# A change to a kernel

A Trainium2 kernel in raw Bass. Each change is traced through the code before it is run; then its result is given, and at the end why.

## The inputs

From the reference program:

~~~python
D_MODEL = 1024
BATCH = 1
SEQ = 256
DEPTH = 2
GRID_W = 64
CTX_LEN = 256
EPS = 1e-6
N_MOD = 6
HEAD_DIM = 64
N_Q_HEADS = 8
N_KV_HEADS = 2
Q_PER_KV = N_Q_HEADS // N_KV_HEADS
WINDOW = 128
ATTN_BLOCK = 128
BAND = 3 * ATTN_BLOCK
ROPE_BASE = 10000.0
FNET_GROUPS = 4
FNET_GROUP_DIM = 128
FNET_WIDTH = FNET_GROUPS * FNET_GROUP_DIM
HYENA_WIDTH = 512
HYENA_ORDER = 2
SHORT_CONV = 3
FILTER_EMB = 33
FILTER_BANDS = (FILTER_EMB - 1) // 2
FILTER_HIDDEN = 64
DECAY_TARGET = 1e-2
FAST_DECAY_PCT = 0.3
SLOW_DECAY_PCT = 1.5
ATTN_WIDTH = N_Q_HEADS * HEAD_DIM
KV_WIDTH = N_KV_HEADS * HEAD_DIM
N_BRANCHES = 3
Q_OFF = 0
K_OFF = Q_OFF + ATTN_WIDTH
V_OFF = K_OFF + KV_WIDTH
F_OFF = V_OFF + KV_WIDTH
H_OFF = F_OFF + FNET_WIDTH
G_OFF = H_OFF + (HYENA_ORDER + 1) * HYENA_WIDTH
IN_WIDTH = G_OFF + N_BRANCHES * D_MODEL
N_EXPERTS = 16
N_GROUPS = 4
EXPERTS_PER_GROUP = N_EXPERTS // N_GROUPS
TOP_K = 2
EXPERT_FF = 1024
EXPERT_BLOCK = 128
~~~

The reference program's inputs, by name, type and shape:

~~~text
x: float32 [1, 256, 1024]
c: float32 [1, 1024]
ctx: float32 [1, 256, 1024]
c_ctx: float32 [1024]
w_mod: float32 [2, 1024, 6144]
b_mod: float32 [2, 6144]
norm_mix: float32 [2, 1024]
norm_ffn: float32 [2, 1024]
w_in: float32 [2, 1024, 5888]
attn_sink: float32 [2, 8]
conv_w: float32 [2, 3, 1536]
conv_b: float32 [2, 1536]
filt_w1: float32 [2, 33, 64]
filt_b1: float32 [2, 64]
filt_freq: float32 [2, 64]
filt_w2: float32 [2, 64, 64]
filt_b2: float32 [2, 64]
filt_w3: float32 [2, 64, 2048]
hyena_bias: float32 [2, 2, 512]
w_branch_attn: float32 [2, 512, 1024]
w_branch_fnet: float32 [2, 512, 1024]
w_branch_hyena: float32 [2, 512, 1024]
w_out: float32 [2, 1024, 1024]
w_router: float32 [1024, 16]
b_router: float32 [16]
w_exp_gate: float32 [2, 16, 1024, 1024]
w_exp_up: float32 [2, 16, 1024, 1024]
w_exp_down: float32 [2, 16, 1024, 1024]
norm_final: float32 [1024]
~~~

## The kernel

This version passes the check below. Parts that the changes do not touch are left out, as marked.

~~~python
from contextlib import ExitStack
import numpy as np
import concourse.bass as bass
from concourse import mybir
F32 = mybir.dt.float32
F32R = mybir.dt.float32r
I32 = mybir.dt.int32
ALU = mybir.AluOpType
ACT = mybir.ActivationFunctionType
AX = mybir.AxisListType
P = 128
D = 1024
KB = D // P
SEQ = 256
DEPTH = 2
# ... lines 16 to 18 left out
NE = 16
# ... lines 20 to 22 left out
SLOT = KB * CH
HALF = SLOT // 2
# ... lines 25 to 31 stand in the diff
W_OFF = {"q": 0, "kv": 512, "f": 768, "v": 1280, "x1": 1792, "x2": 2304, "ga": 2816, "gf": 3840, "gh": 4864}
# ... lines 33 to 45 left out
C_EXP = C_MASK + 2 * 512
C_END = C_EXP + 64
K_ID, K_TRI, K_ONE = 0, 128, 256
K_DFT = 384
K_HY = K_DFT + 2 * 4 * P
K_ROPE = K_HY + 2 * 4 * P
K_MASK = K_ROPE + 2 * 4 * HD
K_EXP = K_MASK + 2 * 512
K_END = K_EXP + 64
# ... lines 55 to 59 left out
def early_blocks(l):
    return [tb for tb in tokens_of(l) if l + 1 == DEPTH or tb in tokens_of(l + 1)]
GOT_EARLY = [1, 3]
GOT_LATE = [2, 3]
def first_chunk(l):
    T = tokens_of(l)
    out = [("row", 0), ("row", 1)] if l == 0 else [("row", 0)]
    for tb in T:
        out.append(("v", tb))
        if l and tb + 1 in T:
            out.append(("row", tb + 1))
# ... lines 71 to 82 left out
def plan_jobs(l):
    T = tokens_of(l)
    S = list(range(len(T) // 2))
    out = []
    def job(who, *name):
        out.append((name, who))
    for step in first_chunk(l):
        if step[0] == "row":
            for half in range(2):
                job("dve", "hT", l, 0, step[1], half)
        else:
            job("act", "in", l, "v", step[1])
    for c in ("x1", "x2"):
        for tb in T:
            job("act", "in", l, c, tb)
        for tb in late_rows(l) if c == "x2" else ():
            for half in range(2):
                job("dve", "hT", l, 0, tb, half)
    for tb in T:
        job("act", "in", l, "q", tb)
    for tb in range(4):
        job("act", "in", l, "kv", tb)
    for tb in T:
        job("act", "in", l, "f", tb)
    for tb in range(4):
        job("act", "kT", l, tb)
    for tb in T:
# ... lines 110 to 135 left out
    for tb in T:
# ... lines 137 to 144 left out
    for tb in T:
# ... lines 146 to 160 left out
def filter_jobs(l, g):
    taps = [[("f3", l, o, sign, tt) for sign in (1, 0) for tt in range(2)] for o in range(2)]
    spec = [[("fk", l, o, b) for b in range(4)] for o in range(2)]
    for o in range(2):
        spec[o].insert(spread_at(l), ("fr", l, o))
    return [[("fl", l, 1)], [("fl", l, 2)], taps[0], taps[1], [("fn", l, 0)], spec[0], [("fn", l, 1)], spec[1]][g]
def spread_at(l):
    return 3 if l else 0
def filter_taker(name):
    return "act" if name[0] == "fr" else "dve"
FILTER_STEPS = 8
GROUPS = [(l, part) for l in range(DEPTH) for part in range(3)]
SCALE_ROWS = [(2, 3), (), (0, 1)]
BIAS_LOADS = [4 + len(SCALE_ROWS[part]) for _, part in GROUPS]
UNITS_BEFORE = [0, KB, 5 * KB, 6 * KB]
# ... lines 176 to 187 left out
ADDED = {}
# ... lines 189 to 195 stand in the diff
    held = np.concatenate([t[:P], t[:P - 1:-1]])
    def by_block(a):
        return a.reshape(2, P, -1).transpose(1, 0, 2).reshape(P, -1)
    const = np.zeros((P, K_END), np.float32)
# ... lines 200 to 220 left out
    const[:, K_EXP:K_END] = np.tile(np.arange(NE), 4)[None]
# ... lines 222 to 224 left out
def hybrid_kernel(nc, A, out):
    jobs = [(("fc",), "dve")]
    for kind, *what in OPENING:
# ... lines 228 to 234 stand in the diff
    taker = dict(jobs)
# ... lines 236 to 261 left out
        for key, _, _ in mix[n_mix:until]:
# ... lines 263 to 272 left out
    with ctx:
        def sb(name, shape, dt=F32):
            return ctx.enter_context(nc.sbuf_tensor(name, shape, dt))
        def sem(name):
            return ctx.enter_context(nc.semaphore(name))
        bank = [ctx.enter_context(nc.psum_tensor(f"bank{i}", [P, 512], F32)) for i in range(8)]
# ... lines 279 to 285 left out
        work = sb("work", [P, 8192])
        mixed_at = -(-nc.sbuf_base // 32) * 32
        mixed = sb("mixed", [P, 7168])
        const = sb("const", [P, K_END])
# ... lines 290 to 300 left out
        def lent(a, n):
            return ring[:, M + a:M + a + n]
        z = lent(0, 6144).rearrange("p (t c n) -> p t c n", t=4, c=3)
        hT_flat = hT[:, :, :].rearrange("p k n -> p (k n)")
# ... lines 305 to 312 left out
        made_spectra = [spectra, mixed[:, 0:4096].rearrange("p (o b n) -> p o b n", o=2, b=4)]
        hstages = [lent(at, 1024).rearrange("p (i n) -> p i n", i=2) for at in (6144, 4096)]
# ... lines 315 to 327 stand in the diff
        zero_i = mixed[:, 2240:2240 + ROWS_PER_PART].bitcast(I32)
        zeros = mixed[0:4, 5632:5632 + 3 * HY]
        scale_shift = work[:, 0:4096].rearrange("p (s j n) -> p s j n", s=2, j=2)
        A_bc, B_bc = scale_shift[:, :, 0, :], scale_shift[:, :, 1, :]
# ... lines 332 to 334 left out
        hrow = work[:, 6144:8192].rearrange("p (i n) -> p i n", i=2)
# ... lines 336 to 362 left out
        place = [mixed[:, at:at + 512].rearrange("p (t n) -> p t n", t=4) for at in (0, 3072)]
        slot_no = mixed[:, 512:640]
# ... lines 365 to 371 stand in the diff
        w_hi = parts("w_hi", [P, N_SPLIT, HALF], ring_at + 4 * M)
# ... lines 373 to 415 left out
# ... lines 416 to 421 stand in the diff
        hp_dram = nc.dram_tensor("hp_dram", (DEPTH * 2, 2 * HALF_ROWS, 3 * HY), F32, kind="Internal").ap()
        ys_dram = nc.dram_tensor("ys_dram", (P * NE, D), F32, kind="Internal").ap()
        ys_over = [nc.dram_tensor(f"ys_over{l}", (P * NE * OVER_BLOCKS[l], D), F32, kind="Internal").ap()
                   for l in range(DEPTH)]
        h2_of = [nc.dram_tensor(f"h2_dram{l}", (P * len(tokens_of(l)), D), F32, kind="Internal").ap() for l in range(DEPTH)]
        row_tok_of = [nc.dram_tensor(f"row_tok{l}", (P * ROWS_PER_PART, 1), I32, kind="Internal").ap()
# ... lines 428 to 434 stand in the diff
# ... lines 435 to 441 left out
        mm_done = sem("mm_done")
# ... lines 443 to 449 left out
        ab_loaded = sem("ab_loaded")
# ... lines 451 to 456 left out
        filt_loaded = [sem(f"filt_loaded{i}") for i in range(DEPTH)]
# ... lines 458 to 475 left out
        ab_second = sem("ab_second")
        hid_ready = sem("hid_ready")
# ... lines 478 to 506 left out
        w_used = sem("w_used")
# ... lines 508 to 516 left out
        combined = sem("combined")
# ... lines 518 to 529 left out
        ctx.enter_context(nc.allow_non_contiguous_dma(reason="small vectors laid along the partitions"))
# ... lines 531 to 537 stand in the diff
            if g == 1:
                return lent(11264, CH), lent(11264 + CH, CH)
# ... lines 540 to 577 left out
        def ready_at(e, p):
            if isinstance(e, int):
                p = p - 8 if e == NE else p
                return (PER_EXPERT * e - 4 if e else 0) + p + 1
            return e * PER_EXPERT + (p - 3)
# ... lines 583 to 589 left out
            return 8 if isinstance(e, int) and e == 0 else PER_EXPERT
# ... lines 591 to 598 stand in the diff
                    (decay[l], A["k_decay"].rearrange("p (i n) -> p i n", i=3)[:, 0:2, :]))
        @block.sync
        def _(sp):
            owner = [None] * N_RAW
            def wait_place(i):
                if owner[i] is not None:
                    sp.wait_ge(owner[i][0], owner[i][1])
            def conv_weights(l, c):
                if c == 2:
                    sp.wait_ge(conv_done, 3 * T_BEFORE[l] + len(tokens_of(l)))
                w, loaded = conv_w[c % 2], convw_loaded[c % 2]
                sp.dma_start(w[:, 0:3, :], A["conv_w"][l, :, c * HY:(c + 1) * HY].partition_broadcast(P)).then_inc(loaded, 16)
                sp.dma_start(w[:, 3, :], A["conv_b"][l, c * HY:(c + 1) * HY].partition_broadcast(P)).then_inc(loaded, 16)
            def conv_rows(l, c, s):
                i = 3 * T_BEFORE[l] + c * len(tokens_of(l)) + 2 * s
                for b in range(2):
                    sp.wait_ge(hp_stored[b], 32 * (i // 2 + 1))
                for tt in range(2):
                    if i >= 2:
                        sp.wait_ge(conv_done, i - 1)
                    if late_rows(l) and c == 0 and tt == 1:
                        sp.wait_ge(rows_ready, ROWS_AT[l, 0] + 4)
                    for j in range(3):
                        r = tt * HALF_ROWS + j
# ... lines 623 to 628 stand in the diff
                sp.dma_start(to, w).then_inc(taps_loaded[0], 16)
            for u in range(KB):
                dst, loaded, _ = unit_at(u)
                sp.dma_start(dst, unit_src(u)).then_inc(loaded, 16)
                if u == 2:
                    sp.dma_start(const[:, 0:K_HY], const_rows[:, 0:K_HY]).then_inc(const_loaded, 16)
            owner[3] = (unit_used, 1)
            n = 0
            for l in range(DEPTH):
                until = layer_start[l + 1] if l + 1 < DEPTH else len(mix)
                while n < until:
                    key, src, last = mix[n]
                    s = slot_at[key][0]
                    if key[0] == "b":
                        dst = ring[:, s * SLOT:(s + 1) * SLOT].rearrange("p (k n) -> p k n", k=4)
                    else:
                        dst = slot(s, src.shape[-1])
                    k2 = dst.shape[1] // 2
                    for half in range(2):
                        wait_place(2 * s + half)
                        part = slice(half * k2, (half + 1) * k2)
                        if key[0] == "b" and key[2] == 0:
                            for g in range(NKV):
                                heads = src[:, 2 * k2 * g + half * k2:2 * k2 * g + (half + 1) * k2, :]
                                sp.dma_start(dst[g * HD:(g + 1) * HD, part, :], heads).then_inc(slot_loaded[2 * s + half], 16)
                        else:
                            sp.dma_start(dst[:, part, :], src[:, part, :]).then_inc(slot_loaded[2 * s + half], 16)
# ... lines 656 to 659 left out
                    if key[0] == "in":
                        seqs = range(len(tokens_of(l)) // 2)
                        if key[2] == "x1":
                            sp.wait_ge(mm_done, DONE[("hT", l, 0, 0, 0)])
                            if l == 0:
# ... lines 665 to 670 stand in the diff
                            if not late_rows(l):
# ... lines 672 to 731 left out
        def _(pool):
            def rows_of(l, j):
                return mod_dram[l, :, j, :].partition_broadcast(P)
# ... lines 735 to 758 left out
            def load_unit(u):
                dst, loaded, _ = unit_at(u)
# ... lines 761 to 781 left out
            pool.dma_start(x[:, 2:4, :], A["ctx"][0].rearrange("(t p) n -> p t n", p=P)).then_inc(x_loaded, 16)
            store_group(0)
            pool.wait_ge(mod_stored, 64)
            for seq, loaded in ((0, ab_loaded), (1, ab_second)):
                pool.dma_start(A_bc[:, seq, :], mod_dram[0, seq, 1, :].partition_broadcast(P)).then_inc(loaded, 16)
                pool.dma_start(B_bc[:, seq, :], mod_dram[0, seq, 0, :].partition_broadcast(P)).then_inc(loaded, 16)
# ... lines 788 to 792 left out
            def store_spectra(l):
                for o in range(2):
# ... lines 795 to 801 stand in the diff
                Lb = NE * l
                pool.wait_ge(mm_done, DONE[("hT", l, 0, 3, 1)])
                pool.dma_start(four_d[:, 0:2 * P], A["k_four"][:, 1024:1280]).then_inc(four_loaded, 16)
                pool.dma_start(four, four_rows).then_inc(four_loaded, 16)
                pool.wait_ge(conv_done, 3 * (T_BEFORE[l] + len(T)))
# ... lines 807 to 883 left out
                for e in range(2, NE + 2 if l + 1 < DEPTH else NE + 1):
                    if e < NE:
                        pool.wait_ge(xt_mm, 2 * (Lb + e - 1))
                        pool.indirect_dma_start(xs[:, e % 2, :], None, h2_of[l][:, :],
# ... lines 888 to 897 stand in the diff
                def gather_end(done):
# ... lines 899 to 965 left out
                if l + 1 == DEPTH:
                    nc.gpsimd.tensor_tensor(pace, pace, pace, ALU.subtract).then_inc(got_ready, 1)
                    pool.wait_ge(got_ready, GOT_EARLY[l])
                    pool.wait_ge(ys_took, 2 * (Lb + NE))
                if l + 1 < DEPTH:
                    for b in range(2):
# ... lines 972 to 979 stand in the diff
# ... lines 980 to 983 left out
            pool.dma_start(final_w, A["norm_final"].partition_broadcast(P)).then_inc(final_loaded, 16)
            pool.wait_ge(final_loaded, 16)
        @block.scalar
        def _(act):
# ... lines 988 to 993 left out
            act.dma_start(c_raw[:, 0, :], A["c"].rearrange("o (p k) -> p (o k)", p=P)).then_inc(c_loaded, 16)
            act.dma_start(c_raw[:, 1, :], A["c_ctx"].rearrange("(p k) -> p k", p=P)).then_inc(c_loaded, 16)
            act.dma_start(frow_id, A["k_const"][0:3 * DEPTH, C_ID:C_ID + 3 * DEPTH]).then_inc(fcol_loaded, 16)
# ... lines 997 to 1002 stand in the diff
                                 ACT.Silu).then_inc(c_ready, 1)
            def squares(ph, tbs, ready):
                for k, tb in enumerate(tbs):
                    ready(k)
                    dump = [hrow[:, i, :] for i in range(2)]
                    if k >= len(dump):
                        act.wait_ge(squared, SQUARES[ph] + k + 1 - len(dump))
                    nc.scalar.activation(dump[k % len(dump)], x[:, tb, :], ACT.Square,
                                         accum_out=stat[:, 0, k:k + 1]).then_inc(squared, 1)
            def square_of(ph, k, tb, out):
                nc.scalar.activation(out, x[:, tb, :], ACT.Square, accum_out=stat[:, 0, k:k + 1]).then_inc(squared, 1)
            def root(ph, at, nt, n=0):
                act.wait_ge(var_ready, ROOTS[ph] + n + 1)
                nc.scalar.activation(stat[:, 2, at:at + nt], stat[:, 1, at:at + nt], ACT.Sqrt).then_inc(root_ready, 1)
            def split_high(key):
                c = SPLIT_NO[key]
                s, v = slot_at[key]
                for q in range(4):
                    act.wait_ge(slot_loaded[2 * s + q // 2], v)
                    if c == 0:
                        act.wait_ge(unit_used, KB)
                    elif key[0] == "o" and key[2] == 1:
                        T = tokens_of(key[1])
                        act.wait_ge(dve_took, TAKEN[("b", key[1], 2, q // 2, T[min(2 * (q % 2) + 1, len(T) - 1)])])
                    else:
                        if q < 3:
                            act.wait_ge(split_used, 3 * (c - 1) + q + 1)
                        else:
                            act.wait_ge(mm_done, DONE[SPLIT[c - 1][1]])
                    cols, n = quarter(key, q)
                    nc.scalar.activation(high_of(key, q)[:, 0:n], ring[:, cols], ACT.Copy).then_inc(split_hi, 1)
                    yield
# ... lines 1035 to 1048 left out
            def weigh(l, tbs, v):
                act.wait_ge(got_ready, v)
                for tb in tbs:
                    k = tokens_of(l).index(tb)
                    act.wait_ge(got_loaded[k], 32 * (l + 1))
                    nc.scalar.activation(got_a[:, k, :], got_a[:, k, :], ACT.Copy, scale=w_tok[:, 0, k:k + 1])\
                        .then_inc(scaled, 1)
            def filter_step(l, g):
                if g < 2:
                    rows = slice(0, 64 if g == 0 else P)
                    act.wait_ge(sin_in, 2 * l + g + 1)
                    nc.scalar.activation(hid[l][rows, 2 + g, :], hid[l][rows, 0, :], ACT.Sin).then_inc(sin_out, 1)
                if g in (2, 3):
                    o = g - 2
                    for sign in (1, 0):
                        for tt in range(2):
                            act.wait_ge(dve_took, TAKEN[("f3", l, o, sign, tt)])
                            nc.scalar.activation(filt_abs[l][o][sign][:, tt, :], filt_pm[l][o][:, sign, tt, :], ACT.Abs)\
                                .then_inc(diff_abs, 1)
                if g in (5, 7):
                    o = g // 7
                    b = take(("fr", l, o))
                    nc.scalar.activation(rnorm[l][o], b[:, :], ACT.Copy).then_inc(act_took, 1)
            for kind, *what in OPENING:
                if kind == "filter":
                    filter_step(*what)
                    if what == [0, 5]:
                        squares(0, range(4), lambda k: act.wait_ge(x_loaded, 32))
# ... lines 1077 to 1080 left out
            for l in range(DEPTH):
                T = tokens_of(l)
                Lb = NE * l
                def rows_high(tb):
                    for half in range(2):
                        high_parts(l, tb, half, ("hT", l, 0, tb, half), hT_high)
                for tb in T:
                    rows_high(tb)
                if late_rows(l):
                    weigh(l - 1, late_rows(l), GOT_LATE[l - 1])
                def late_square(tb):
                    act.wait_ge(combined, T_BEFORE[l - 1] + tb + 1)
                    square_of(2 * l, tb, tb, got_a[:, tb, :])
# ... lines 1094 to 1097 left out
                for c, name in enumerate(("v", "x1", "x2")):
                    ahead = split_high(("in", l, ("x1", "x2", "q")[c]))
# ... lines 1100 to 1120 left out
                    for _ in ahead:
# ... lines 1122 to 1128 stand in the diff
                ahead = split_high(("in", l, "kv"))
# ... lines 1130 to 1140 left out
                ahead = split_high(("in", l, "f"))
# ... lines 1142 to 1149 left out
                ahead = split_high(("g", l, 0, 0))
# ... lines 1151 to 1332 left out
                expert(NE - 2, 0)
# ... lines 1334 to 1342 stand in the diff
                with act.If(busiest > P):
                    with act.Fori(0, OVER_BLOCKS[l] * NE) as k:
# ... lines 1345 to 1354 left out
                        for half in range(2):
                            t = nc.scalar.activation(over_hT[:, 4 * half:4 * half + 4, :],
                                                     bank[6 + half][:, :].rearrange("p (k n) -> p k n", k=4), ACT.Copy)
                        t.then_inc(o["he"], 1)
# ... lines 1359 to 1373 stand in the diff
                square_of(4, k, k, hrow[:, k, :])
                root(4, k, 1, k)
        @block.vector
        def _(dve):
# ... lines 1378 to 1405 left out
            def add_unit(l, br, kind, q):
# ... lines 1407 to 1410 left out
                src, loaded, v = unit_at(u)
# ... lines 1412 to 1423 left out
                    ins.then_inc(unit_added, 1)
# ... lines 1425 to 1432 stand in the diff
# ... lines 1433 to 1440 left out
                if n:
                    link(nc.vector.memset(hid[l][64:P, 3, 0:1], 0.0))
                    nc.vector.tensor_scalar(hid[l][:, 2, :], hid[l][:, 3, :], side, None, ALU.mult).then_inc(hid_ready, 1)
            def taps(l, o):
                pm = filt_pm[l][o]
                dve.wait_ge(taps_loaded[l], 48)
                for sign in (1, 0):
                    for tt in range(2):
                        b = take(("f3", l, o, sign, tt))
                        TT(pm[:, sign, tt, :], b[:, :], decay[l][:, tt, :], ALU.mult).then_inc(dve_took, 1)
                        yield
                sizes = filt_abs[l][o]
                for tt in range(2):
                    dve.wait_ge(diff_abs, 8 * l + 4 * o + 2 + tt + 1)
                    TT(sizes[1][:, tt, :], sizes[0][:, tt, :], sizes[1][:, tt, :], ALU.max).then_inc(abs_ready, 1)
# ... lines 1456 to 1465 left out
            def tap_spectra(l, o, beside=()):
                dve.wait_ge(act_took, TAKEN[("fr", l, o)])
                for k in range(4):
                    b = take(("fk", l, o, k))
                    TT(made_spectra[l][:, o, k, :], b[:, :], rnorm[l][o], ALU.mult).then_inc(dve_took, 1)
                    dve.wait_ge(dve_took, took[0])
                    for _ in beside:
                        break
            def filter_step(l, g):
                if g < 2:
                    hidden_layer(l, g)
                elif g in (2, 3):
                    for _ in taps(l, g - 2):
                        pass
                elif g in (4, 6):
                    tap_norm(l, g // 6)
                else:
                    tap_spectra(l, g // 7)
            def inverse_rms(ph, at, nt, n=0):
                cols = slice(at, at + nt)
                s0, s1, s2, s3, s4 = (stat[:, i, cols] for i in range(5))
                dve.wait_ge(squared, SQUARES[ph] + at + nt)
                nc.vector.tensor_scalar(s1, s0, 1.0 / D, EPS, ALU.mult, ALU.add).then_inc(var_ready, 1)
                dve.wait_ge(root_ready, ROOTS[ph] + n + 1)
                link(nc.vector.reciprocal(s3, s2))
                link(TT(s4, s3, s3, ALU.mult))
                link(TT(s4, s4, s1, ALU.mult))
                link(nc.vector.tensor_scalar(s4, s4, -0.5, 1.5, ALU.mult, ALU.add))
                link(TT(s3, s3, s4, ALU.mult))
# ... lines 1495 to 1534 left out
            def first_norm(l, low=()):
                ph = 2 * l
                dve.wait_ge(ab_loaded, 32 * (ph + 1))
                T = tokens_of(l)
                for tb in T:
                    if tb >= 2:
                        dve.wait_ge(mm_done, DONE[("hT", l, 0, tb - 2, 1)])
                    if l == 0 and tb == 2:
# ... lines 1543 to 1548 stand in the diff
                        low_rows(l, tb - 1)
                        for _ in low:
# ... lines 1551 to 1557 stand in the diff
                    modulated(hrow[:, tb % 2, :], tb, tb)
            def add_last(l, k, tb):
                for n in range(2):
                    dve.wait_ge(last_placed, 2 * k + n + 1)
                    xt = x[:, tb, n * CH:(n + 1) * CH]
                    TT(xt, xt, bank[4 + 2 * k + n][:, :], ALU.add).then_inc(last_added, 1)
                dve.wait_ge(last_added, 2 * k + 2)
            def combine_last(l, k, tb):
# ... lines 1566 to 1568 left out
                nc.vector.scalar_tensor_tensor(out=x[:, tb, :], in0=end_b[:, k, :], scalar=w_tok[:, 1, k:k + 1],
                                               in1=x[:, tb, :], op0=ALU.mult, op1=ALU.add).then_inc(combined, 1)
                dve.wait_ge(combined, T_BEFORE[l] + k + 1)
            def combine(l, k, tb):
                dve.wait_ge(g_loaded, 16 * (2 * l + 2))
                dve.wait_ge(got_ready, GOT_EARLY[l] if tb in early_blocks(l) else GOT_LATE[l])
                dve.wait_ge(got_loaded[k], 32 * (l + 1))
                dve.wait_ge(scaled, T_BEFORE[l] + k + 1)
                ga, gb = got_a[:, k, :], got_b[:, k, :]
                link(nc.vector.scalar_tensor_tensor(out=gb, in0=gb, scalar=w_tok[:, 1, k:k + 1], in1=ga,
                                                    op0=ALU.mult, op1=ALU.add))
                link(TT(gb, gb, G_bc[:, tb // 2, :], ALU.mult))
                TT(x[:, tb, :], x[:, tb, :], gb, ALU.add).then_inc(combined, 1)
                dve.wait_ge(combined, T_BEFORE[l] + k + 1)
            def rotate(row, tb, nh, j):
# ... lines 1584 to 1589 left out
                TT(t0, row.rearrange("p (h d) -> p h d", h=nh), cos, ALU.mult).then_inc(dve_step, 1)
# ... lines 1591 to 1595 left out
                if nh == NH:
                    a = rope_tmp[:, 0, :].rearrange("p (g j d) -> p g j d", g=2, j=4)
# ... lines 1598 to 1604 stand in the diff
                def convolve(c):
# ... lines 1606 to 1968 left out
                def take_ys(e, par):
                    dve.wait_ge(w_used, ready_at(e + 1, 11) + Wb)
                    if l + 1 == DEPTH and isinstance(e, int) and e == 1:
                        dve.wait_ge(zero_rows_stored, 16)
                    if not (isinstance(e, int) and e < 2):
                        dve.wait_ge(ys_stored[par], (e - par) * 8 + 8 * Lb)
                    for n in range(2):
                        gated(ys[:, par, n * CH:(n + 1) * CH], n, down_at(e)).then_inc(ys_took, 1)
# ... lines 1977 to 2026 left out
# ... lines 2027 to 2039 stand in the diff
# ... lines 2040 to 2047 left out
                    if l + 1 == DEPTH:
# ... lines 2049 to 2068 stand in the diff
                        add_last(l, k, tb)
                    for k, tb in enumerate(T):
# ... lines 2071 to 2077 left out
        def _(pe):
# ... lines 2079 to 2087 left out
            def mm(o, a, b, first, last):
                return nc.tensor.matmul(o, a, b, start=first, stop=last)
# ... lines 2090 to 2096 left out
            unit = [0]
            def modulation():
# ... lines 2099 to 2101 left out
                src, loaded, v = unit_at(u)
# ... lines 2103 to 2122 left out
            def ride(l, br, kind, at):
                if (br, kind, at) in SUMS[l]:
# ... lines 2125 to 2135 stand in the diff
                for j in range(4):
                    for tt in range(2):
                        ins = mm(b[:, j:j + 1], filt_abs[l][o][1][:, tt, j * P:(j + 1) * P], ones[:, 0:1], tt == 0, tt == 1)
                ins.then_inc(mm_done, 1)
            def tap_spectra(l, o):
                for k, (blk, sign) in enumerate(((FR0, 0), (FR1, 0), (FI0, 1), (FI1, 1))):
                    if k == spread_at(l):
                        pe.wait_ge(norm_spread, 2 * l + o + 1)
                        b = begin("fr", l, o)
                        mm(b[:, :], ones, norm_at[l][o].rearrange("p j n -> p (j n)"), True, True).then_inc(mm_done, 1)
                    b = begin("fk", l, o, k)
                    for tt in range(2):
                        ins = mm(b[:, :], dft[:, tt, blk, :], filt_pm[l][o][:, sign, tt, :], tt == 0, tt == 1)
# ... lines 2149 to 2164 stand in the diff
                elif g in (4, 6):
                    if l == 0 and g == 4:
                        pe.wait_ge(const_loaded, 16)
                    tap_norm(l, g // 6)
                else:
                    tap_spectra(l, g // 7)
            pe.wait_ge(fcol_loaded, 16 * 7)
            b = begin("fc")
            mm(b[:, 0:3 * DEPTH], frows.rearrange("p h n -> p (h n)"), frow_id, True, True).then_inc(mm_done, 1)
# ... lines 2174 to 2179 left out
            for l in range(DEPTH):
# ... lines 2181 to 2233 left out
                            part_products(b, lo, tb, key, q, tb == T[-1])
                for kind, tb in first_chunk(l):
                    if kind == "row":
                        turn_row(0, tb, tb, hrow[:, tb % 2, :])
                    else:
                        project(("in", l, "v"), [("in", l, "v", tb)], [tb], ready=lambda tb: ("hT", l, 0, tb, 1))
                for c in ("x1", "x2", "q", "kv", "f"):
                    tbs = range(4) if c == "kv" else T
# ... lines 2242 to 2499 left out
                def expert(e, par, last=False):
                    gate_up(e, par)
                    down(e - 1, 1 - par, 0)
# ... lines 2503 to 2510 stand in the diff
# ... lines 2511 to 2513 left out
# ... lines 2514 to 2521 stand in the diff
                if l + 1 < DEPTH:
                    pe.wait_ge(ys_took, 2 * (Lb + NE))
                with pe.If(busiest > P):
                    if l + 1 == DEPTH:
                        pe.wait_ge(ys_took, 2 * (Lb + NE))
                    with pe.Fori(0, OVER_BLOCKS[l] * NE) as k:
# ... lines 2528 to 2542 left out
                        for n in range(2):
                            for kk in range(KB):
                                t = mm(bank[n][:, :], over_hT[:, kk, :], slot(4 + n)[:, kk, :], kk == 0, kk == KB - 1)
                        t.then_inc(o["d"], 1)
                    pe.wait_ge(o["ys"], OVER_BLOCKS[l] * NE)
                if l + 1 < DEPTH:
                    for g in range(2, FILTER_STEPS):
                        filter_step(l + 1, g)
                else:
                    for k in range(nt):
                        for n in range(2):
# ... lines 2554 to 2560 left out
def _constants():
# ... lines 2562 to 2565 left out
    const = np.zeros((128, C_END), f32)
# ... lines 2567 to 2600 left out
    const[:, C_EXP:C_END] = np.tile(np.arange(16), 4)[None]
# ... lines 2602 to 2609 left out
    tt = pos / f32(255)
# ... lines 2611 to 2613 left out
    feats = np.concatenate([tt[:, None], np.cos(arg), -np.sin(arg)], -1).T
# ... lines 2615 to 2640 left out
~~~

## The check

Each version is built for the chip and then run in the instruction-level simulator with its race detector on. The run must end, and the outputs must be finite and agree with the reference within bounds. A version can fail by a data race, a semaphore race, a deadlock, NaN or inf, wrong values, a read of memory that it has not written, or a refusal by the build. The simulator fills memory that was never written with NaN and refuses most reads of bytes that still belong to an earlier tile.

## Change 1, to the kernel above

~~~diff
--- before.py
+++ after.py
@@ -25,7 +25,6 @@
 N_RAW, N_SPLIT = 6, 3
 N_BANK = 7
 MOD_BANK = 7
-EARLY_BANK = 5
 UNIT = 4 * CH
 PER_EXPERT = 12
 PER_LAYER = PER_EXPERT * NE
@@ -189,7 +188,8 @@
 for _u in range(2 * KB, 6 * KB):
     ADDED[_u] = ADDED.get(_u - 1, 0) + VECTORS[_u // KB]
 OPENING = [("filter", 0, 0), ("filter", 0, 1), ("unit", 0), ("filter", 0, 2), ("unit", 1), ("unit", 2), ("filter", 0, 3),
-           ("unit", 3), ("unit", 4), ("filter", 0, 4), ("unit", 5), ("filter", 0, 6), ("unit", 6), ("unit", 7),
+           ("filter", 1, 0), ("unit", 3), ("unit", 4), ("filter", 0, 4), ("unit", 5), ("filter", 1, 1), ("filter", 0, 6),
+           ("unit", 6), ("unit", 7),
            ("group", 0), ("filter", 0, 5), ("filter", 0, 7)]
 def mirrored_constants():
     p, t, f = np.arange(P), np.arange(SEQ), np.arange(SEQ)
@@ -228,7 +228,7 @@
         if kind == "filter":
             jobs += [(n, filter_taker(n)) for n in filter_jobs(*what)]
     for l in range(DEPTH):
-        for g in range(FILTER_STEPS if l else 0):
+        for g in range(2, FILTER_STEPS if l else 0):
             jobs += [(n, filter_taker(n)) for n in filter_jobs(l, g)]
         jobs += plan_jobs(l)
     order = [n for n, _ in jobs]
@@ -315,13 +315,14 @@
         gate_half = [lent(at, 2048).rearrange("p (t n) -> p t n", t=4) for at in (10240, 8192)]
         merge_tmp = lent(7168, 512)
         out_tmp = lent(7680, 512)
-        hid = [a.rearrange("p (i n) -> p i n", i=4) for a in (lent(11264, 1024), mixed[:, 2560:3584])]
+        hid = [a.rearrange("p (i n) -> p i n", i=4) for a in (lent(11264, 1024), mixed[:, 3328:4352])]
+        hid_out = [hid[0][:, 2:4, :], work[:, 7616:8128].rearrange("p (i n) -> p i n", i=2)]
         pq = lent(11264, 1024).rearrange("p (i n) -> p i n", i=2)
         w3 = [mixed[:, at:at + 1024].rearrange("p (o n) -> p o n", o=2) for at in (0, 6144)]
         decay = [t.rearrange("p (i n) -> p i n", i=2) for t in (mixed[:, 1024:2048], work[:, 6144:7168])]
-        feats = [mixed[0:33, 2304:2560], work[0:33, 7168:7424]]
-        w1 = [mixed[0:33, 2048:2112], work[0:33, 7424:7488]]
-        w2 = [mixed[0:64, 2112:2240], work[0:64, 7488:7616]]
+        feats = mixed[0:33, 2304:2560]
+        w1 = [mixed[0:33, 2048:2112], mixed[0:33, 4352:4416]]
+        w2 = [mixed[0:64, 2112:2240], mixed[0:64, 4416:4544]]
         norm_at = [[filt_abs[l][o][0][:, 0, :].rearrange("p (j n) -> p j n", j=4) for o in range(2)] for l in range(DEPTH)]
         rnorm = [[filt_abs[0][0][0][:, 1, :], mixed[:, 2560:3072]], [filt_abs[1][0][0][:, 1, :], lent(0, 512)]]
         rcol = [mixed[:, at:at + 8].rearrange("p (o j) -> p o j", o=2) for at in (3300, 5120)]
@@ -365,7 +366,7 @@
         silu = mixed[:, 4096:5120].rearrange("p (i n) -> p i n", i=2)
         hexp = mixed[:, 5120:6144].rearrange("p (i n) -> p i n", i=2)
         ys = work[:, 2048:4096].rearrange("p (i n) -> p i n", i=2)
-        over_xT = work[:, 0:1024].rearrange("p (k n) -> p k n", k=KB)
+        over_xT = hT_flat[:, 1024:2048].rearrange("p (k n) -> p k n", k=KB)
         over_hT = hT_flat[:, 0:1024].rearrange("p (k n) -> p k n", k=KB)
         def parts(name, shape, at):
             return nc.alloc_sbuf_tensor_at(name, shape, F32R, offset=at)
@@ -416,6 +417,7 @@
         pace = fcol[:, 0, 0:2]
         idx_beyond = c_raw[:, 0, :].rearrange("p (i t) -> p i t", i=2).bitcast(I32)
         const_rows, four_rows = (nc.inline_tensor(a, name=n).ap() for n, a in mirrored_constants().items())
+        hid_dram = nc.dram_tensor("hid_dram", (P, 2, SEQ), F32, kind="Internal").ap()
         spec_dram = nc.dram_tensor("spec_dram", (DEPTH, P, 2 * 4 * HY), F32, kind="Internal").ap()
         x_dram = nc.dram_tensor("x_dram", (P * 2, D), F32, kind="Internal").ap()
         mod_dram = nc.dram_tensor("mod_dram", (DEPTH, 2, 6, D), F32, kind="Internal").ap()
@@ -428,7 +430,8 @@
                       for l in range(DEPTH)]
         slot_loaded = [sem(f"slot_loaded{i}") for i in range(6)]
         const_loaded = sem("const_loaded")
-        const_rest = sem("const_rest")
+        CONST_MOVED, HID_STORED, HID_LOADED = 16, 32, 48
+        rest_moved = sem("rest_moved")
         small_loaded = sem("small_loaded")
         c_loaded = sem("c_loaded")
         c_ready = sem("c_ready")
@@ -531,7 +534,7 @@
         block = ctx.enter_context(nc.Block())
         T_BEFORE = [0, 4]
         SQUARES = [0, 4, 8, 12, 14]
-        ROOTS = [0, 1, 5, 7, 9]
+        ROOTS = [0, 1, 5, 8, 10]
         ROWS_AT = {(0, 0): 0, (0, 1): 4, (1, 0): 8, (1, 1): 12}
         N_SMALL = 16 * 4
         def group_stage(g):
@@ -591,8 +594,7 @@
         def down_at(e):
             return 2 if isinstance(e, int) and e == NE - 1 else 0
         def filter_weights(l):
-            return ((w1[l], A["filt_w1"][l]), (feats[l], A["k_feats"]), (w2[l][:, 0:64], A["filt_w2"][l]),
-                    (w2[l][:, 64:128], A["filt_w2"][l]))
+            return ((w1[l], A["filt_w1"][l]), (w2[l][:, 0:64], A["filt_w2"][l]), (w2[l][:, 64:128], A["filt_w2"][l]))
         def tap_weights(l):
             w = A["filt_w3"][l].rearrange("h (o d n) -> d h o n", o=2, d=2)
             return ((w3[l][0:64, :, :], w[0]), (w3[l][64:128, :, :], w[1]),
@@ -623,6 +625,7 @@
                         sp.dma_start(stage[:, i % 2, 2 - j if tt else j, :], hp_dram[2 * l + s, r:r + P, c * HY:(c + 1) * HY])\
                             .then_inc(stage_loaded[i % 2], 16)
                     i += 1
+            sp.dma_start(feats, A["k_feats"]).then_inc(filt_loaded[0], 16)
             for dst, src in filter_weights(0):
                 sp.dma_start(dst, src).then_inc(filt_loaded[0], 16)
             for to, w in tap_weights(0):
@@ -665,6 +668,7 @@
                                 sp.wait_ge(mod_stored, 64)
                                 sp.wait_ge(zero_stored, 64)
                             conv_weights(l, 0)
+                            sp.wait_ge(rest_moved, HID_STORED)
                             for o in range(2):
                                 sp.wait_ge(spec_stored[o], 16 * (l + 1))
                             conv_weights(l, 1)
@@ -795,7 +799,10 @@
                     pool.wait_ge(dve_took, TAKEN[("fk", l, o, 3)])
                     pool.dma_start(spec_dram[l, :, o * 4 * HY:(o + 1) * 4 * HY],
                                    made_spectra[l][:, o, :, :].rearrange("p b n -> p (b n)")).then_inc(spec_stored[o], 16)
-            pool.dma_start(const[:, K_HY:], const_rows[:, K_HY:]).then_inc(const_rest, 16)
+            pool.dma_start(const[:, K_HY:], const_rows[:, K_HY:]).then_inc(rest_moved, 16)
+            pool.wait_ge(rest_moved, CONST_MOVED)
+            pool.wait_ge(hid_ready, 2)
+            pool.dma_start(hid_dram, hid[1][:, 2:4, :]).then_inc(rest_moved, 16)
             store_spectra(0)
             for l in range(DEPTH):
                 T = tokens_of(l)
@@ -888,10 +895,14 @@
                                                 bass.IndirectOffsetOnAxis(ap=idx_exp[:, e:e + 1], axis=0))\
                             .then_inc(xs_loaded[e % 2], 16)
                     if e == 2 and l + 1 < DEPTH:
-                        for dst, src in filter_weights(l + 1):
-                            pool.dma_start(dst, src).then_inc(filt_loaded[l + 1], 16)
+                        pool.wait_ge(rest_moved, HID_STORED)
+                        pool.dma_start(hid_out[1], hid_dram).then_inc(rest_moved, 16)
                         for dst, src in tap_weights(l + 1):
                             pool.dma_start(dst, src).then_inc(taps_loaded[l + 1], 16)
+                    if e == NE + 1:
+                        pool.wait_ge(w_used, ready_at(NE - 1, 7) + l * PER_LAYER)
+                        pool.dma_start(B_bc[:, 0, :], mod_dram[l + 1, 0, 0, :].partition_broadcast(P)).then_inc(ab_loaded, 16)
+                        pool.dma_start(A_bc[:, 0, :], mod_dram[l + 1, 0, 1, :].partition_broadcast(P)).then_inc(ab_loaded, 16)
                     pool.wait_ge(ys_took, 2 * (Lb + e - 1))
                     pool.dma_start(ys_rows[:, e - 2, :], ys[:, e % 2, :]).then_inc(ys_stored[e % 2], 16)
                 o = over[l]
@@ -972,8 +983,8 @@
                         pool.wait_ge(ys_stored[b], 8 * (Lb + NE))
                     early = early_blocks(l)
                     gather_outputs(early, len(early), GOT_EARLY[l])
-                    pool.dma_start(B_bc, rows_of(l + 1, 0)).then_inc(ab_loaded, 16)
-                    pool.dma_start(A_bc, rows_of(l + 1, 1)).then_inc(ab_loaded, 16)
+                    pool.dma_start(B_bc[:, 1, :], mod_dram[l + 1, 1, 0, :].partition_broadcast(P)).then_inc(ab_second, 16)
+                    pool.dma_start(A_bc[:, 1, :], mod_dram[l + 1, 1, 1, :].partition_broadcast(P)).then_inc(ab_second, 16)
                     gather_outputs(late_rows(l + 1), len(T), GOT_LATE[l])
                     for tb in range(2):
                         pool.wait_ge(combined, tb + 1)
@@ -997,6 +1008,8 @@
             for i, name in enumerate(("filt_b1", "filt_freq", "filt_b2")):
                 for half in range(2):
                     act.dma_start(frows[DEPTH * i:DEPTH * (i + 1), half, :], A[name]).then_inc(fcol_loaded, 16)
+            for dst, src in filter_weights(1):
+                act.dma_start(dst, src).then_inc(filt_loaded[1], 16)
             act.wait_ge(c_loaded, 32)
             nc.scalar.activation(c_act.rearrange("p k (i s) -> p k i s", s=2),
                                  c_raw[:, :, :].rearrange("p s k -> p k s").unsqueeze(2).broadcast_to([P, KB, 16, 2]),
@@ -1122,7 +1135,7 @@
                         pass
                     if c == 0 and late_rows(l):
                         late_square(late_rows(l)[1])
-                        root(2 * l, 2, 2, 1)
+                        root(2 * l, 2, 2, 2)
                     if c == 2:
                         for tb in late_rows(l):
                             rows_high(tb)
@@ -1334,9 +1347,6 @@
                 expert(NE - 1, 1)
                 high(NE, 10)
                 high(NE, 11)
-                if l + 1 < DEPTH:
-                    filter_step(l + 1, 0)
-                    filter_step(l + 1, 1)
                 o = over[l]
                 act.wait_ge(dve_took, TAKEN[("tot", l)])
                 busiest = act.value_load(most[0:1, 0:1], min_val=0, max_val=512)
@@ -1359,15 +1369,20 @@
                     act.wait_ge(o["d"], OVER_BLOCKS[l] * NE)
                 if l + 1 < DEPTH:
                     act.wait_ge(lo_done, (l + 1) * PER_LAYER)
-                    for _ in split_high(("in", l + 1, "v")):
-                        pass
+                    ahead = split_high(("in", l + 1, "v"))
                     for g in (2, 3):
+                        for _ in range(2):
+                            next(ahead)
                         filter_step(l + 1, g)
-                    weigh(l, early_blocks(l), GOT_EARLY[l])
+                    for k in range(2):
+                        weigh(l, [T[k]], GOT_EARLY[l])
                     filter_step(l + 1, 5)
-                    squares(2 * (l + 1), range(2), lambda k: act.wait_ge(combined, T_BEFORE[l] + k + 1))
-                    root(2 * (l + 1), 0, 2)
-                    filter_step(l + 1, 7)
+                    for k in range(2):
+                        act.wait_ge(combined, T_BEFORE[l] + k + 1)
+                        square_of(2 * (l + 1), k, k, hrow[:, 1, :])
+                        root(2 * (l + 1), k, 1, k)
+                        if k == 0:
+                            filter_step(l + 1, 7)
             nc.scalar.activation(c_raw[:, 1, 0:1], c_raw[:, 1, 0:1], ACT.Sqrt)
             for k in range(2):
                 act.wait_ge(combined, T_BEFORE[1] + k + 1)
@@ -1425,8 +1440,6 @@
             def hidden_layer(l, n):
                 rows = slice(0, 64 if n == 0 else P)
                 b = take(("fl", l, n + 1))
-                if l:
-                    b = bank[EARLY_BANK - n]
                 h0, h1 = hid[l][rows, 0, :], hid[l][rows, 1, :]
                 nc.vector.tensor_scalar(h0, b[rows, 0:SEQ], fcol[rows, l, 2 * n:2 * n + 1], fcol[rows, l, 1:2],
                                         ALU.add, ALU.mult).then_inc(dve_took, 1)
@@ -1543,6 +1556,7 @@
                         dve.wait_ge(ab_second, 32)
                     if l and tb:
                         low_rows(l, tb - 1)
+                        inverse_rms(ph, tb, 1, tb)
                     if tb >= 2 or l and tb:
                         modulated(hrow[:, tb % 2, :], tb, tb)
                     if l == 0 and tb:
@@ -1551,7 +1565,8 @@
                             pass
                 low_rows(l, T[-1])
             def late_norm(l, low):
-                inverse_rms(2 * l, 2, 2, 1)
+                inverse_rms(2 * l, 2, 2, 2)
+                dve.wait_ge(ab_second, 64)
                 for tb in late_rows(l):
                     next(low)
                     dve.wait_ge(mm_done, DONE[("hT", l, 0, tb - 2, 1)])
@@ -1598,7 +1613,7 @@
                     b2 = rope_tmp[:, 1, :].rearrange("p (g j d) -> p g j d", g=2, j=4)
                     return TT(row.rearrange("p (j g d) -> p g j d", g=2, j=4), a, b2, ALU.add)
                 return TT(row, rope_tmp[:, 0, 0:w], rope_tmp[:, 1, 0:w], ALU.add)
-            dve.wait_ge(const_rest, 16)
+            dve.wait_ge(rest_moved, CONST_MOVED)
             for l in range(DEPTH):
                 T = tokens_of(l)
                 nt = len(T)
@@ -2027,13 +2042,10 @@
                 take_ys(NE - 2, 0)
                 low(NE, 10)
                 low(NE, 11)
-                if l + 1 < DEPTH:
-                    filter_step(l + 1, 0)
-                    filter_step(l + 1, 1)
+                take_ys(NE - 1, 1)
                 o = over[l]
                 dve.wait_ge(dve_took, TAKEN[("tot", l)])
                 busiest = dve.value_load(most[0:1, 0:1], min_val=0, max_val=512)
-                take_ys(NE - 1, 1)
                 with dve.If(busiest > P):
                     dve.wait_ge(ys_stored[0], 8 * (Lb + NE))
                     with dve.Fori(0, OVER_BLOCKS[l] * NE) as k:
@@ -2049,20 +2061,18 @@
                         dve.wait_ge(got_ready, GOT_EARLY[l])
                 if l + 1 < DEPTH:
                     low = split_low(("in", l + 1, "v"))
-                    made = taps(l + 1, 0)
-                    for _ in low:
-                        next(made)
-                    for _ in made:
-                        pass
-                    filter_step(l + 1, 3)
+                    for g in (2, 3):
+                        filter_step(l + 1, g)
+                        for _ in range(2):
+                            next(low)
                     filter_step(l + 1, 4)
-                    for k in range(2):
-                        combine(l, k, T[k])
+                    combine(l, 0, T[0])
                     filter_step(l + 1, 5)
                     filter_step(l + 1, 6)
-                    inverse_rms(2 * (l + 1), 0, 2)
+                    inverse_rms(2 * (l + 1), 0, 1, 0)
                     dve.wait_ge(ab_loaded, 32 * (2 * (l + 1) + 1))
                     modulated(hrow[:, 0, :], 0, 0)
+                    combine(l, 1, T[1])
                     filter_step(l + 1, 7)
                 else:
                     for k, tb in enumerate(T):
@@ -2125,11 +2135,13 @@
                     sum_units(SUMS[l][br, kind, at])
             def taps(l, o):
                 pe.wait_ge(hid_ready, l + 1)
+                if l:
+                    pe.wait_ge(rest_moved, HID_LOADED)
                 pe.wait_ge(taps_loaded[l], 48)
                 for sign in (1, 0):
                     for tt in range(2):
                         b = begin("f3", l, o, sign, tt)
-                        mm(b[:, :], hid[l][:, 3 - sign, tt * P:(tt + 1) * P], w3[l][:, o, :], True, True).then_inc(mm_done, 1)
+                        mm(b[:, :], hid_out[l][:, 1 - sign, tt * P:(tt + 1) * P], w3[l][:, o, :], True, True).then_inc(mm_done, 1)
             def tap_norm(l, o):
                 pe.wait_ge(abs_ready, 4 * l + 2 * o + 2)
                 b = begin("fn", l, o)
@@ -2149,16 +2161,12 @@
                     ins.then_inc(mm_done, 1)
             def filter_step(l, g):
                 if g == 0:
-                    pe.wait_ge(filt_loaded[l], 64)
+                    pe.wait_ge(filt_loaded[l], 48 if l else 64)
                     b = begin("fl", l, 1)
-                    if l:
-                        b = bank[EARLY_BANK]
-                    mm(b[0:64, 0:SEQ], w1[l], feats[l], True, True).then_inc(mm_done, 1)
+                    mm(b[0:64, 0:SEQ], w1[l], feats, True, True).then_inc(mm_done, 1)
                 elif g == 1:
                     pe.wait_ge(sin_out, 2 * l + 1)
                     b = begin("fl", l, 2)
-                    if l:
-                        b = bank[EARLY_BANK - 1]
                     mm(b[:, 0:SEQ], w2[l], hid[l][0:64, 2, :], True, True).then_inc(mm_done, 1)
                 elif g in (2, 3):
                     taps(l, g - 2)
@@ -2503,8 +2511,6 @@
                     turn_h(e)
                     if not last:
                         turn_xs(e + 1, 1 - par)
-                    elif l + 1 < DEPTH:
-                        filter_step(l + 1, 0)
                     down(e - 1, 1 - par, 1)
                 expert(1, 1)
                 with pe.Fori(0, NE // 2 - 2) as i:
@@ -2514,8 +2520,6 @@
                 expert(NE - 1, 1, last=True)
                 down(NE - 1, 1, 0)
                 down(NE - 1, 1, 1)
-                if l + 1 < DEPTH:
-                    filter_step(l + 1, 1)
                 o = over[l]
                 pe.wait_ge(dve_took, TAKEN[("tot", l)])
                 busiest = pe.value_load(most[0:1, 0:1], min_val=0, max_val=512)
~~~

### Trace

1. Hunks in order.
   - `EARLY_BANK` goes.
   - `OPENING` gains ("filter",1,0) and ("filter",1,1), and the layer job lists start at g=2.
   - `hid[1]` moves to mixed 3328:4352. `hid_out[1]` is work 7616:8128. `feats` becomes one buffer. `w1[1]` and `w2[1]` move to mixed 4352:4544.
   - `over_xT` moves to hT_flat 1024:2048.
   - `hid_dram` is new, and `const_rest` becomes `rest_moved` with levels 16/32/48.
   - `ROOTS` becomes [0,1,5,8,10].
   - `filter_weights` has three loads; sp loads feats separately and gains a wait for 32.
   - Pool stores and reloads hid, and splits the layer-1 A/B load between `ab_loaded` and `ab_second`.
   - Act loads layer-1 filter weights at the start, and its layer boundary is reordered.
   - DVE drops bank overrides, takes root n=1 in `first_norm`, moves `take_ys(NE-1,1)` and reorders the boundary.
   - PE reads `hid_out`, waits for 48, and drops the early filter steps.

2. Job lists. `for g in range(2, FILTER_STEPS if l else 0)` is empty for l=0 and 2..7 for l=1. The fl jobs of layer 1 now come from `OPENING`, so each job exists once. All three engines lose their `filter_step(l+1,0/1)` calls. Act's printed `OPENING` loop calls `filter_step(*what)` for every filter entry. The corresponding loops on PE and DVE are left out. With the overrides gone, `begin` and `take` use the list's bank. Layer-0 jobs shift by two banks, and the hard-coded expert banks' entry waits are left out.

3. Sine chain. Does it count correctly when layer 1 runs early? Act waits `sin_in` 2*l+g+1: 1, 2, then 3, 4 in opening order. PE g=1 waits `sin_out` 2*l+1: 1, then 3. Three sines have been issued before that wait: (0,0), (0,1), (1,0). `hid_ready` goes 1 then 2, and PE's layer-0 taps wait for 1. None depends on a later opening item, so no cycle appears.

4. Weights. `filt_loaded[0]` receives feats plus three loads: 64. `filt_loaded[1]` receives three from act: 48. PE waits `48 if l else 64`. The shared `feats` was covered by the layer-0 wait for 64 earlier on PE. Shapes are 33x64 against 33x256, and 64x128 against 64x256, as before.

5. Space in mixed during the opening. Printed neighbours are w3[0] 0:1024, decay[0] to 2048, w1/w2 to 2240, zero_i 2240:2304, feats 2304:2560, rnorm 2560:3072, rcol[0] 3300:3308, and zeros from 5632. hid[1] starts at 3328 and w2[1] ends at 4544: disjoint from all. Declarations of some other buffers are left out.

6. Later overwrite of hid[1]. `conv_weights(l, 0)` is issued before the new wait; `conv_weights(l, 1)` and the rows come after `sp.wait_ge(rest_moved, HID_STORED)`. The addresses of `conv_w` and `stage` are left out. If weights and rows fill mixed in order (2048+2048+3072 = 7168), conv_w[0] ends at 2048 and never meets hid[1]. The wait for 32 implies `hid_ready` 2, so w1, w2 and feats have also been read.

7. `rest_moved`. Pool issues const (16) and waits for 16, so the hid store cannot supply part of DVE's wait for 16. The store makes 32. Pool waits for 32 before the reload, which makes 48. The Trainium skill warns that two DMAs in flight sharing a semaphore can satisfy a wait early; here each is fully landed before the next is issued. The DRAM read-after-write is ordered by that same wait, and PE waits for 48.

8. hid store contents. The sine writes row 3, the memset on it is linked, and the multiply writing row 2 carries `hid_ready`. Pool waits for 2, then stores `hid[1][:, 2:4, :]`, [128,2,256], the shape of `hid_dram`. PE formerly read index `3 - sign`; now `hid_out` index `1 - sign`, shifted by 2: the same data. For l=0 it is a view of hid[0].

9. `hid_out[1]` lies inside hrow[:,1] (7168:8192). The load happens at e==2, where 7168:7616 was already loaded with filter weights; no printed name uses the remainder then. Later `square_of(..., hrow[:, 1, :])` overwrites it. Is PE finished? Act first runs `filter_step(l + 1, 5)`, which takes ("fr",1,0); PE issues that after both `taps`, and the skill says matmuls complete in program order. Closed.

10. Two squares dump into the same hrow[:,1]. The old `squares` helper waits on `squared` before reusing a dump. Here `root(.., 0, 1, 0)` waits `var_ready` ROOTS[2]+1 = 6, which DVE raises only after `squared` >= 8+0+1 = 9. The first square is therefore complete before the second starts. DVE's write of hrow[:,1] for tb 1 follows `inverse_rms(ph, 1, 1, 1)`, which waited `squared` 10.

11. Root counts. Phase 2 has n=0, n=1 and the late pair n=2: three, numbers 6, 7, 8. Phase 3 starts at 8 and phase 4 at 10. Act and DVE both use n=2 for the late pair; `SQUARES[2]+4` = 12 agrees.

12. Boundary deadlock check. DVE: taps 0, two lows, taps 1, two lows, step 4, combine 0, steps 5 and 6, inverse_rms 0, modulated, combine 1, step 7. Act: two highs, abs 0, two highs, abs 1, weigh both, fr 0, square and root 0, fr 1, square and root 1. From act, combine 1 needs only `scaled` 2, already given. fr 1 needs DVE step 6, whose predecessors need nothing after act's root 0: wait, DVE's inverse_rms 0 needs root 0, and act reaches it before fr 1.
    Correction of wording only: act's root 0 waits `combined` 1, before DVE steps 5 and 6. Its `var_ready` comes after step 6, which waits on PE's norm, not on act's fr 1. No cycle.

13. Generators. `split_high` yields four times, each after its activation, so four `next` calls issue everything. `split_low` is left out; the old loop paired it with four taps yields, and four `next` calls match if it has the same form.

14. A/B reload. A_bc[:,0] and B_bc[:,0] are work 0:2048; seq 1 is 2048:4096, the ys bytes. At e=17 pool waits w_used 12*15-4+7+1 = 184, met once expert 15's gate/up weights have all been used, after expert 14's turn of xs 15. `over_xT` vacated work 0:1024, which this load would otherwise share. Seq 1 is loaded after both `ys_stored` waits for 128. `ab_loaded` goes 32, 64, 96 against 32*(2+1) = 96, and `ab_second` 32 then 64 against the new wait in `late_norm`. The overflow input buffer and the waits on layer-1 `mod_stored` are left out.

15. `take_ys(NE-1,1)` waits `w_used` ready_at(16,11) = 192-4+3+1 = 192, raised by PE's last down, which does not depend on anything from DVE's boundary filter steps. Pool at e=17 needs 184, already past. No cycle.

16. Weighing: no printed line gives a fault. The riskiest access is the square dump over `hid_out[1]`, closed by act's `take(("fr", l, o))` in step 5 of the filter; next is the early A/B load over work 0:2048, closed for the regular experts by the wait for 184. Residual risk lies in the shifted banks and unseen overflow buffers. The forecast is a pass.

Verdict before the run: it passes the check (chance of passing: 73 in 100).

### Result

The version deadlocked.

~~~text
DeadlockException: Deadlock detected!
simulate(): machine quiescent with 11 timeline(s) still parked — deadlock:
  Core 0: ACT waits for DVE, DVE waits for ACT.
  The program has branches, so an instruction said to be still to come may never run.
  Core 0: ACT is stuck at I-2625 (Activation, kernel.py:1029): var_ready (Sem139) is 6 and must be >= 7. DVE I-5457 (TensorScalarPtr, kernel.py:1501) would add 1, but comes 3 instructions after I-5452, where DVE is stuck; 5 more instructions would add to it.
  Core 0: DVE is stuck at I-5452 (TensorTensor, kernel.py:1405): hT_high (Sem158) is 8 and must be >= 9. ACT I-2627 (Activation, kernel.py:1051) would add 1, but comes 1 instruction after I-2625, where ACT is stuck; 7 more instructions would add to it.
  Core 0: PE is stuck at I-10943 (EventSemaphore, just before kernel.py:2099): dve_took (Sem129) is 160 and must be >= 162. DVE I-5452 (TensorTensor, kernel.py:1405) would add 1, but DVE is stuck at it; 64 more instructions would add to it.
  Core 0: PL is 
~~~

## Trying a fix

ACT is stuck in `root` with `var_ready` 6 and a target of 7: `ROOTS[2]` + 1 + 1, the new `root(2 * (l + 1), k, 1, k)` with k = 1. ACT reaches the layer-1 `rows_high(tb)` only after it. DVE waits for `hT_high` 9 in the low-part code, reached from `first_norm` by `low_rows(l, tb - 1)` at tb = 1. The hunk placed `inverse_rms(ph, tb, 1, tb)`, which supplies `var_ready` 7, after that call, so each engine waits for the other. PE's 160 against 162 only follows DVE; the PL entry is cut off. With ACT's order kept, the variance step must precede anything needing layer-1 high parts. Swapping the two calls supplies this and keeps the per-row roots. `late_norm` already takes its root before `next(low)`.

~~~diff
--- before.py
+++ after.py
@@ -1556,6 +1556,6 @@
                         dve.wait_ge(ab_second, 32)
                     if l and tb:
+                        inverse_rms(ph, tb, 1, tb)
                         low_rows(l, tb - 1)
-                        inverse_rms(ph, tb, 1, tb)
                     if tb >= 2 or l and tb:
                         modulated(hrow[:, tb % 2, :], tb, tb)
~~~

`inverse_rms` for row 1 needs `squared` 10, which ACT gives before its second root, and `combined` 2 is already given. DVE then raises `var_ready` to 7, ACT finishes that root and goes on to `rows_high`, and `low_rows` can proceed. No count or address changes, and the write to the second `hrow` half stays after both calls. The remaining risk is a fault that the deadlock hid, likely in left-out waits around the late rows or the split A/B loads. Chance of passing: 80 in 100.

The patched version passed the check.

The pass confirms that the swap removes the cycle; the patched version was not run on a chip. The body of `low_rows` is left out, so its wait for `hT_high` is read from the message; the pass after moving that one call bears it out. The patch cures the fault. It gives up only DVE's chance to start row 0's low parts before root 1, which ACT's order never allowed.

## Why change 1 failed

The rule is that an increment must not stand behind a wait that is met only by work which the waiting engine issues later. It comes from the two in-order streams in the code. Before the change, `inverse_rms(2 * (l + 1), 0, 2)` ran at the boundary, ahead of every layer-1 `low_rows`, so one root over both columns could be met. A chip would likely hang as well: the Trainium skill's page on debugging hangs names unsatisfiable semaphore waits as a usual cause.

The trace in hindsight. The forecast was wrong. Step 12 is where it failed. It listed ACT's order as ending in "square and root 1", then tested combine 1, fr 1 and root 0, never root 1, and closed with "No cycle". DVE's list there stopped at step 7 of the boundary, and nothing in it raises `var_ready` for root 1.

Step 10 had already placed the partner: DVE's `inverse_rms(ph, 1, 1, 1)` in `first_norm`. Step 11 then matched the root numbers 6, 7, 8 without asking what precedes each increment. The diff prints `low_rows(l, tb - 1)` immediately before that call, and the printed `for tb in T: rows_high(tb)` opens ACT's next layer. Following root 1 one step past the layer edge would have shown this order and raised the question of what `low_rows` waits for; its body is left out, and the run's message supplies the answer.

Step 16's statement that no printed line gives a fault rested on step 12 and is wrong too: the printed lines show the increment for root 1 behind `low_rows`. It named the square dump and the early A/B load as the riskiest accesses and left the residual risk to banks and buffers, although the changed order of waits was the larger risk. The arithmetic of steps 14 and 15 (184 and 192) recounts correctly.

To carry over. When a change splits one wait into several and moves a partner's increment into the next layer, trace every instance, the last included, and check that no wait before the increment can be met only by work the waiting engine issues later, directly or through a third engine. Matching semaphore totals do not show this.
